# A change to a kernel

A Trainium2 kernel in raw Bass. Each change is traced through the code before it is run; then its result is given, and at the end why.

## The inputs

From the reference program:

~~~python
D_MODEL = 1024
BATCH = 1
SEQ = 256
DEPTH = 1
DEC_BATCH = 1
DEC_SEQ = 4096
PAST_LEN = 512
GRID_W = 64
D_MIX = 1024
W_GRP = 256
HEAD_DIM = 64
N_HEADS_A = W_GRP // HEAD_DIM
WIN_H = 8
WIN_W = 16
CONV_W = 3
N_FOURIER = 4
N_HEADS_D = 4
DK = 64
DV = 64
GATE_RANK = 16
GLA_TAU = 16.0
CHUNK = 64
RMS_EPS = 1e-6
N_IN = 14 * W_GRP + 2 * GATE_RANK
kernel_name = 'hybrid_dit_na_conv_fnet_gla_step'
_drawn_inputs = setup_inputs
def setup_inputs(seed: int = 0) -> dict:
    key = jax.random.key(seed)
    ks = jax.random.split(key, 24)
    nrm = lambda kk, shape, s: jax.random.normal(kk, shape, jnp.float32) * s
    return {
        'x_prompt': nrm(ks[0], (BATCH, SEQ, D_MODEL), 1.0),
        'x_sample': nrm(ks[1], (DEC_BATCH, DEC_SEQ, D_MODEL), 1.0),
        'cache_k': nrm(ks[2], (DEC_BATCH, DEPTH, N_HEADS_A, PAST_LEN, HEAD_DIM), 1.0),
        'cache_v': nrm(ks[3], (DEC_BATCH, DEPTH, N_HEADS_A, PAST_LEN, HEAD_DIM), 1.0),
        'state_gla': nrm(ks[4], (DEC_BATCH, DEPTH, 2, N_HEADS_D, DK, DV), 0.5),
        'c': nrm(ks[5], (DEC_BATCH, D_MODEL), 1.0),
        'c_ctx': nrm(ks[6], (D_MODEL,), 1.0),
        'norm_g': 1.0 + nrm(ks[7], (DEPTH, D_MODEL), 0.02),
        'w_mod': nrm(ks[8], (DEPTH, D_MODEL, 3 * D_MODEL), 0.5 * D_MODEL ** -0.5),
        'b_mod': nrm(ks[9], (DEPTH, 3 * D_MODEL), 0.02),
        'w_in': nrm(ks[10], (DEPTH, D_MODEL, N_IN), D_MODEL ** -0.5),
        'q_norm_g': 1.0 + nrm(ks[11], (DEPTH, HEAD_DIM), 0.02),
        'k_norm_g': 1.0 + nrm(ks[12], (DEPTH, HEAD_DIM), 0.02),
        'rpb': nrm(ks[13], (DEPTH, N_HEADS_A, 2 * WIN_H - 1, 2 * WIN_W - 1), 0.1),
        'conv_w': nrm(ks[14], (DEPTH, CONV_W, W_GRP), CONV_W ** -0.5),
        'gla_up_f': nrm(ks[15], (DEPTH, GATE_RANK, W_GRP), GATE_RANK ** -0.5),
        'gla_bias_f': nrm(ks[16], (DEPTH, W_GRP), 0.1),
        'gla_up_b': nrm(ks[17], (DEPTH, GATE_RANK, W_GRP), GATE_RANK ** -0.5),
        'gla_bias_b': nrm(ks[18], (DEPTH, W_GRP), 0.1),
        'gla_norm_g': 1.0 + nrm(ks[19], (DEPTH, DV), 0.02),
        'w_out': nrm(ks[20], (DEPTH, D_MIX, D_MODEL), D_MIX ** -0.5),
    }
def setup_inputs(seed=0):
    import zlib
    import numpy as np
    out = dict(_drawn_inputs(seed))
    spreads = {}
    factors = {'cache_k': 8.0,
     'cache_v': 8.0,
     'state_gla': 8.0,
     'q_norm_g': 8.0,
     'k_norm_g': 3.13,
     'rpb': 8.0,
     'gla_norm_g': 8.0}
    for name, (base, spread) in spreads.items():
        noise = np.random.default_rng([zlib.crc32(name.encode()), seed]).standard_normal(out[name].shape)
        drawn = base * np.exp(spread * noise) if base else spread * noise
        out[name] = __import__('jax').numpy.asarray(drawn.astype(out[name].dtype))
    for name, factor in factors.items():
        out[name] = (out[name] * factor).astype(out[name].dtype)
    return out
~~~

## The kernel

This version passes the check below. Parts that the changes do not touch are left out, as marked.

~~~python
from contextlib import ExitStack, contextmanager
import numpy as np
import concourse.bass as bass
from concourse import mybir
F32 = mybir.dt.float32
F32R = mybir.dt.float32r
ACT = mybir.ActivationFunctionType
ALU = mybir.AluOpType
AX = mybir.AxisListType
P = 128
DM = 1024
K8 = DM // P
N_PROMPT = 256
N_GRID = 4096
N_TOK = N_GRID + N_PROMPT
GRID_W = 64
ROWS = N_GRID // GRID_W
PAST = 512
W_GRP = 256
HD = 64
NH = 4
WIN_H = 8
WIN_W = 16
# ... lines 24 to 27 left out
LAST = N_TOK // P - 1
# ... lines 29 to 31 left out
R_V, R_G, R_GD, R_VD, R_W = 512, 768, 1024, 1280, 1536
SCAN_W = 1040
QB_R, QB_C, WIN_KR, WIN_KC = 8, 16, 15, 32
COL_BASE = (0, 8, 24, 32)
# ... lines 36 to 39 left out
SKIP = (1, 2)
# ... lines 41 to 44 left out
        def sem(name):
            sems.append(nc.alloc_semaphore(name=name))
            return sems[-1]
# ... lines 48 to 51 left out
def ahead(eng, *values):
    for v in values:
        if not isinstance(v, int):
            eng.compute_val(v)
def kind(t):
    return int(isinstance(t, int) and t >= N_GRID // P)
def tile_pairs(eng, apart=2):
# ... lines 59 to 64 left out
def token_rows(io, sample, prompt, t, j):
    return io[prompt][0, bass.ds((t - N_GRID // P) * P, P), :] if j else io[sample][0, bass.ds(t * P, P), :]
# ... lines 67 to 72 left out
def modulation_stage(nc, io, keep):
    with stage(nc) as (ctx, new_sem):
        sb = lambda name, shape, dt=F32: ctx.enter_context(nc.sbuf_tensor("m_" + name, shape, dt))
        sem = lambda name: new_sem("m_" + name)
        SLOTS = 4
        BLOCKS = 3 * DM // 512
# ... lines 79 to 92 left out
        small_in, idn, silu_c, c_mm, c_sb, rows_mm, rows_sb, scaled, out_done = (
            sem(n) for n in ("small_in", "idn", "silu_c", "c_mm", "c_sb", "rows_mm", "rows_sb", "scaled", "out_done"))
# ... lines 95 to 100 left out
        def _(sp):
            for n, name in enumerate(("c", "c_ctx")):
                src = io[name] if n == 0 else io[name].rearrange("(a n) -> a n", a=1)
# ... lines 104 to 113 left out
        def _(pool):
# ... lines 115 to 122 left out
            for e, c in enumerate((0, 1, 3)):
                for q in range(QB_C):
                    col = c * QB_C + q
                    first = min(max(col - WIN_W // 2, 0), GRID_W - WIN_W)
# ... lines 127 to 189 left out
        last = pe.matmul(out, left_lo(k), right_hi(k), start=False, stop=(k == K8 - 1))
    return last
def weight_pieces(blocks):
    out, at, group = [], 0, 0
# ... lines 194 to 210 left out
def projection_stage(nc, io, keep, which, early=None):
# ... lines 212 to 217 left out
    with stage(nc) as (ctx, new_sem):
        pre = f"p{which}_"
        sb = lambda name, shape, dt=F32: ctx.enter_context(nc.sbuf_tensor(pre + name, shape, dt))
        ps = lambda name, shape: ctx.enter_context(nc.psum_tensor(pre + name, shape, F32))
        sem = lambda name: new_sem(pre + name)
        w_hi = sb("w_hi", [P, K8, width], F32R)
        w_lo = sb("w_lo", [P, K8, width], F32R)
        xr = [sb(f"xr{s}", [P, DM]) for s in range(2)]
# ... lines 226 to 235 left out
        (w_hi_done, w_lo_done, small_in, consts, sq_done, ve_done, rstd_done, diag_done, spread, normed, shifted, hi_done,
         lo_done, mm) = (sem(n) for n in (
# ... lines 238 to 240 left out
        xr_in = [sem(f"xr_in{s}") for s in range(2)]
        xt_in = [sem(f"xt_in{s}") for s in range(2)]
        bank_free = [sem(f"bank_free{g}") for g in range(G)]
        rows_sent = [sem(f"rows_sent{s}") for s in range(2)]
        t_sent = [sem(f"t_sent{s}") for s in range(2)]
        if which == 0:
            rows = [sb(f"rows{s}", [P, R_W]) for s in range(2)]
            w_raw = [sb(f"w_raw{s}", [P, 1024]) for s in range(2)] + [rows[s][:, 0:1024] for s in range(2)]
# ... lines 249 to 251 left out
            ps_q = ps("ps_q", [P, 4, P])
# ... lines 253 to 268 left out
            ps_g = ps("ps_g", [P, 4, P])
# ... lines 270 to 274 left out
        else:
            w_raw = [sb(f"w_raw{s}", [P, 1024]) for s in range(4)]
            rows = [sb(f"rows{s}", [P, 3, W_GRP]) for s in range(2)]
# ... lines 278 to 280 left out
            u_tok = sb("u_tok", [P, W_GRP])
            u_t = sb("u_t", [P, 2, P])
            dft = sb("dft", [P, 2 * P])
# ... lines 284 to 289 stand in the diff
        block = ctx.enter_context(nc.Block())
        FIRST = 2
# ... lines 292 to 305 stand in the diff
                load_turned(t, t, 0)
            for n, (k, nk, c0, wd, a0, _) in enumerate(pieces):
                if n >= 4:
# ... lines 309 to 314 left out
            def send_gla(t):
                tok = t * P
# ... lines 317 to 320 left out
                for d, apart, at in ((0, 512, 1024), (1, 520, 512)):
                    to = io["scan"][d, bass.ds(t, 1)].rearrange("a k n -> (a k) n")
                    for h in range(2):
                        half = slice(h * HD, h * HD + HD)
                        sp.dma_start(to[:, 0:2 * apart].rearrange("k (x n) -> k x n", x=2)[:, :, h * 2 * P:(h + 1) * 2 * P],
                                     turned[half, 2 * d:2 * d + 2, :]).then_inc(gla_sent, 16)
# ... lines 327 to 332 stand in the diff
                keys = slice(row_base(b) * GRID_W, (row_base(b) + WIN_KR) * GRID_W)
                for to, name, p, at in (("q_hi", "qk_hi", 0, queries), ("q_lo", "qk_lo", 0, queries), ("k_hi", "qk_hi", 2, keys), ("k_lo", "qk_lo", 2, keys)):
                    sp.dma_start(early[to][:, :, :].bitcast(F32), io[name][p:p + 2, :, at].rearrange("p k t -> k p t")).then_inc(early_in, 16)
            for t, s, j in token_tiles(sp, FIRST, 4):
                if early and isinstance(t, int) and t == 1:
                    load_early()
# ... lines 339 to 344 stand in the diff
                    load_rows(t + 3, 1 - s, kind(t + 3))
                if more(t, 2):
                    sp.wait_ge(lo_done, t + 1)
                    load_turned(t + 2, s, kind(t + 2))
                if which == 0:
# ... lines 350 to 352 left out
                    sp.dma_start(io["qk_hi"][:, :, bass.ds(tok, P)].rearrange("b p t -> p b t"), qkt[:, :, :].bitcast(F32)).then_inc(t_sent[0], 16)
                    sp.wait_ge(bank_free[G_V], t + 2)
                    sp.wait_ge(bank_free[G_VD], t + 2)
                    sp.dma_start(io["p1"][bass.ds(tok, P), :], rows[s][:, R_V:R_V + P1_W]).then_inc(rows_sent[s], 16)
                    for d in range(2):
                        sp.dma_start(io["kv"][d, bass.ds(tok, P), W_GRP:2 * W_GRP], rows[s][:, R_VD:R_W]).then_inc(rows_sent[s], 16)
                    if j:
                        sp.wait_ge(qk_ready, t + 1)
                        for name, c0 in (("new_cache_k", W_GRP), ("new_cache_v", R_V)):
                            sp.dma_start(io[name][0, 0, :, tok - N_GRID:tok - N_GRID + P, :].rearrange("h s d -> s h d"),
                                         rows[s][:, c0:c0 + W_GRP].rearrange("s (h d) -> s h d", h=NH)).then_inc(cache_out, 16)
# ... lines 364 to 375 stand in the diff
                for s in range(2):
                    sp.wait_ge(t_sent[s], 16 * (LAST + 2))
                    sp.wait_ge(rows_sent[s], 16 + 48 * (LAST // 2 + 1))
# ... lines 379 to 386 stand in the diff
        def _(pool):
            pool.memset(half_pow[:, :], -0.5).then_inc(consts, 1)
            pool.memset(eps[:, 0:1], DM * EPS).then_inc(consts, 1)
            pool.memset(eps[:, 1:9], HD * EPS).then_inc(consts, 1)
            pool.memset(ones[:, :], 1.0).then_inc(consts, 1)
            pool.wait_ge(consts, 4)
            if which == 1:
                pool.memset(zero[:, :], 0.0).then_inc(consts, 1)
                pool.wait_ge(consts, 5)
                for row in (0, N_GRID + 1, N_TOK + 2):
                    pool.dma_start(io["conv_u"][row:row + 1, :], zero[:, :]).then_inc(zero_out, 16)
            else:
                pool.memset(up[:, :, :], 0.0).then_inc(consts, 1)
                pool.memset(reset[:, :], 1.0).then_inc(consts, 1)
                pool.wait_ge(consts, 6)
                pool.memset(aug[2 * RANK:2 * RANK + 1, :], 1.0).then_inc(consts, 1)
                pool.wait_ge(consts, 7)
                pool.memset(reset[:, :].rearrange("p (c t) -> p c t", t=HD)[:, :, 0:1], 0.0).then_inc(consts, 1)
# ... lines 405 to 434 left out
            for t, s, j in token_tiles(pool, FIRST, 2):
                if which == 0 and not (isinstance(t, int) and t == 0):
# ... lines 437 to 439 left out
                if which == 0:
# ... lines 441 to 448 left out
            if which == 0:
                keys(LAST)
        @block.scalar
        def _(act):
            if which == 0:
                act.dma_start(gqk[:, 0:HD], io["q_norm_g"].broadcast_to([P, HD])).then_inc(small_in, 16)
# ... lines 455 to 460 stand in the diff
                act.sem_inc(qkt_sb, 1)
                act.preload_act_table_set("natural_log_exp_and_others")
            else:
                act.sem_inc(dft_sb, 1)
            def square(t, s):
                act.wait_ge(xr_in[s], (t - s) * 8 + 16)
                if not isinstance(t, int) or t > 1:
                    act.wait_ge(ve_done, t - 1)
                act.activation(xr[s][:, :], xr[s][:, :], ACT.Square, accum_out=ss[s][:, :]).then_inc(sq_done, 1)
            def high(t, s):
                act.wait_ge(mm, t * G + G)
                act.wait_ge(shifted, t + 1)
                act.activation(h_hi[s][:, :, :], xt[s][:, :, :], ACT.Copy).then_inc(hi_done, 1)
# ... lines 474 to 480 left out
            def decays(t):
# ... lines 482 to 489 left out
                for d, end, order in ((0, HD - 1, 1), (1, 0, -1)):
                    last = act.activation(dec[:, d, :].rearrange("k (a n) -> k a n", a=2), grow[:, d, :].rearrange("k (a n t) -> k a n t", a=2, t=HD)[:, :, ::order, end], ACT.Copy)
# ... lines 492 to 494 left out
            def keep_keys(t):
# ... lines 496 to 498 left out
                act.activation(ke_rows, ps_g[:, :, :].rearrange("p a b -> p (a b)"), ACT.Copy).then_inc(ke_sb, 1)
            square(0, 0)
            square(1, 1)
            for n, (k, nk, c0, wd, a0, _) in enumerate(pieces):
# ... lines 503 to 505 left out
                act.activation(w_hi[:, k:k + nk, a0:a0 + wd], w_raw[n % 4][:, 0:nk * wd].rearrange("p (k n) -> p k n", k=nk),
                               ACT.Copy).then_inc(w_hi_done, 1)
            act.wait_ge(w_lo_done, len(pieces))
            for t, s, j in token_tiles(act, FIRST, 2):
                if more(t, 2):
                    square(t + 2, s)
                done, stored = (t - s) * 8 + 16, (t - s) * 24 + 16
                if which == 0:
                    act.wait_ge(mm, mm_at(t, G_QK))
                    act.wait_ge(qk_ss, t + 1)
                    act.activation(squares[:, :], ps_m[G_QK][:, :], ACT.Square).then_inc(qk_sq, 1)
                    act.wait_ge(rows_sent[s], stored)
                    act.wait_ge(mm, mm_at(t, G_V))
                    act.activation(rows[s][:, R_V:R_G], ps_m[G_V][:, 0:W_GRP], ACT.Copy)
# ... lines 520 to 525 left out
                    act.wait_ge(t_sent[0], t * 16 + 16)
                    act.activation(qkt[:, :, :], ps_q[:, :, :], ACT.Copy).then_inc(qkt_sb, 1)
                    act.activation(rows[s][:, R_G:R_GD], ps_m[G_V][:, W_GRP:512], ACT.Silu).then_inc(bank_free[G_V], 1)
                    act.wait_ge(mm, mm_at(t, G_VD))
                    act.activation(rows[s][:, R_VD:R_W], ps_m[G_VD][:, 0:W_GRP], ACT.Copy)
                    act.activation(rows[s][:, R_GD:R_VD], ps_m[G_VD][:, W_GRP:512], ACT.Silu).then_inc(bank_free[G_VD], 1)
# ... lines 532 to 536 left out
                    act.activation(dq[:, :, :].rearrange("k a c -> k (a c)"), ps_g[:, :, :].rearrange("p a b -> p (a b)"), ACT.Copy).then_inc(dq_sb, 1)
                    decays(t)
                else:
                    stored = (t - s) * 16 + 16
                    act.wait_ge(mm, mm_at(t, 0))
                    act.activation(u_tok[:, :], ps_m[0][:, 0:W_GRP], ACT.Copy).then_inc(u_done, 1)
                    act.wait_ge(rows_sent[s], stored)
# ... lines 544 to 554 stand in the diff
        @block.tensor
        def _(pe):
            pe.sem_inc(mm, 2 * G)
            def spread_norm(t, s):
# ... lines 559 to 561 left out
                pe.matmul(ps_r[:, s, :], ones[:, :], diag[s][:, :], start=True, stop=True).then_inc(spread, 1)
            def turn_keys(t):
                pe.wait_ge(ke_done, 2 * t + 2)
                pe.wait_ge(dq_sb, t + 1)
# ... lines 566 to 573 stand in the diff
            for t, s, j in token_tiles(pe, FIRST, 2):
                pe.wait_ge(lo_done, t + 1)
                first = isinstance(t, int) and t == 0
                def group(g):
                    a, b = starts[g], starts[g + 1]
                    pe.wait_ge(w_lo_done, sum(1 for p in pieces if p[5] <= g))
                    if which == 0 and g == G_A:
                        if not first:
# ... lines 582 to 585 left out
                    if b - a < P:
                        product(pe, ps_m[g][0:b - a, 0:P], lambda k: w_hi[:, k, a:b], lambda k: w_lo[:, k, a:b],
                                lambda k: h_hi[s][:, k, :], lambda k: h_lo[s][:, k, :]).then_inc(mm, 1)
                        return
                    product(pe, ps_m[g][:, 0:b - a], lambda k: h_hi[s][:, k, :], lambda k: h_lo[s][:, k, :],
                            lambda k: w_hi[:, k, a:b], lambda k: w_lo[:, k, a:b]).then_inc(mm, 1)
# ... lines 592 to 595 left out
                if which == 0:
                    if not first:
# ... lines 598 to 602 left out
                    for b in range(4):
                        last = pe.transpose(ps_q[:, b, :], rows[s][:, b * P:(b + 1) * P], keep["ident"][:, :])
# ... lines 605 to 610 left out
                    pe.wait_ge(bank_free[G_QKD], t + 2)
                    if not first:
                        pe.wait_ge(ke_sb, t)
                    for b in range(4):
# ... lines 615 to 620 stand in the diff
                    last.then_inc(u_mm, 1)
                    group(2)
                    pe.wait_ge(u_sb, t + 1)
                    pe.wait_ge(dft_sb, t + 1)
# ... lines 625 to 627 left out
            if which == 0:
                turn_keys(LAST)
        @block.vector
        def _(dve):
            for s in range(2):
                dve.sem_inc(rows_sent[s], 16)
            if which == 0:
                for q in range(2):
# ... lines 636 to 644 stand in the diff
                dve.tensor_tensor(xt[s][:, :, :], xt[s][:, :, :], ps_r[:, s, :].unsqueeze(1).broadcast_to([P, K8, P]), ALU.mult).then_inc(normed, 1)
                dve.wait_ge(normed, t + 1)
                for k in range(K8):
# ... lines 648 to 667 left out
            if which == 0:
                dve.wait_ge(small_in, 32)
# ... lines 670 to 676 left out
                dve.wait_ge(consts, 8)
            for t, s, j in token_tiles(dve, FIRST, 2):
                if which == 0:
# ... lines 680 to 686 left out
                    dve.wait_ge(rows_sent[s], (t - s) * 24 + 16)
# ... lines 688 to 695 left out
                    dve.wait_ge(mm, mm_at(t, G_A))
                    dve.tensor_copy(aug[0:2 * RANK, :], ps_m[G_A][0:2 * RANK, 0:P]).then_inc(aug_done, 1)
                    dve.wait_ge(mm, mm_at(t, G_QKD))
# ... lines 699 to 736 left out
def attention_scan_stage(nc, io, keep, early):
# ... lines 738 to 743 left out
    GRID_T = N_GRID // P
    BLOCKS = ROWS // QB_R
    BQ = QB_R * GRID_W
    BK = WIN_KR * GRID_W
    LAST_STEP = STEPS - 1
    with stage(nc) as (ctx, new_sem):
        sb = lambda name, shape, dt=F32: ctx.enter_context(nc.sbuf_tensor("a_" + name, shape, dt))
        sem = lambda name: new_sem("a_" + name)
        two = lambda name, shape, dt=F32: [sb(f"{name}{s}", shape, dt) for s in range(2)]
# ... lines 753 to 769 left out
        sums = sb("sums", [P, 2, 2])
# ... lines 771 to 819 left out
        def _(sp):
            def load_keys(jb, b, kb, low):
                tok, n = (N_GRID, N_PROMPT) if b is None else (key_at(b) * GRID_W, BK)
                sp.dma_start((k_lo if low else k_hi)[kb][:, :, 0:n].bitcast(F32),
                             io["qk_lo" if low else "qk_hi"][2:4, :, bass.ds(tok, n)].rearrange("p k t -> k p t")).then_inc(k_in[kb], 16)
            def load_queries(jb, b, kb):
                tok, n = (N_GRID, N_PROMPT) if b is None else (b * BQ, BQ)
                for to, name in ((q_hi, "qk_hi"), (q_lo, "qk_lo")):
                    sp.dma_start(to[kb][:, :, 0:n].bitcast(F32), io[name][0:2, :, bass.ds(tok, n)].rearrange("p k t -> k p t")).then_inc(q_in[kb], 16)
            def load_values(i, b, c):
# ... lines 830 to 834 left out
                for m in range(4):
                    tok = (key_at(b) + 4 * m) * GRID_W + COL_BASE[c]
                    if isinstance(b, int):
                        src = io["p1"][(key_at(b) + 4 * m) * GRID_W:(key_at(b) + 4 * m + 4) * GRID_W, P1_V:P1_G]
                    else:
                        src = io["p1"][bass.ds((key_at(b) + 4 * m) * GRID_W, 4 * GRID_W), P1_V:P1_G]
# ... lines 841 to 849 left out
            def load_bias(e, b):
                for q in range(QB_R):
                    r = b * QB_R + q
                    first = min(max(r - WIN_H // 2, 0), ROWS - WIN_H)
# ... lines 854 to 906 left out
                        sp.dma_start(io["od"][d, bass.ds(tile_of(d, i - 1) * P, P), :], od_sb[1 - c % 2][:, d, :]).then_inc(od_sent[1 - c % 2], 16)
            sp.wait_ge(od_done, STEPS)
            for d in DIRS:
                sp.dma_start(io["od"][d, bass.ds(tile_of(d, LAST_STEP) * P, P), :], od_sb[LAST_STEP % 2][:, d, :]).then_inc(od_sent[LAST_STEP % 2], 16)
# ... lines 911 to 984 left out
        def _(act):
# ... lines 986 to 1022 left out
            first = (0, 0, BLOCKS - 1, 0, 0)
# ... lines 1024 to 1044 left out
        def _(pe):
            def scores(local, context):
                todo = []
                if local[0] and local[0][2] is not None:
                    (i, jb, b, c, kb), h = local
                    rows, m = head_rows(h), h // 2
                    keys = lambda k: k[rows, m, :].rearrange("k (r x) -> k r x", x=GRID_W)[:, :, COL_BASE[c]:COL_BASE[c] + WIN_KC]
                    todo.append((ps_w[h % 2][:, 0:N_WIN], q_hi_t[c % 2][rows, m, :], q_lo_t[c % 2][rows, m, :], keys(k_hi[kb]), keys(k_lo[kb])))
                if context[0]:
                    (i, jb, b, c, kb), h = context
                    rows, m = head_rows(h), h // 2
# ... lines 1056 to 1144 left out
            first = (0, 0, BLOCKS - 1, 0, 0)
# ... lines 1146 to 1165 left out
        def _(dve):
# ... lines 1167 to 1169 left out
            def maxima(tile, h):
# ... lines 1171 to 1173 left out
                if b is None:
                    dve.tensor_reduce(neg_m[:, p:p + 1], ps_c[p][:, 0:N_PROMPT], AX.X, ALU.max, negate=True).then_inc(max_done, 1)
# ... lines 1176 to 1197 left out
            def second_update(i):
                dve.wait_ge(new_set, i + 1)
                if isinstance(i, int) and i == GRID_T - 1:
# ... lines 1201 to 1203 left out
            first = (0, 0, BLOCKS - 1, 0, 0)
            dve.wait_ge(clear, 4)
            dve.wait_ge(mask_set, 2)
            maxima(first, 0)
            maxima(first, 1)
            for tile in query_tiles(dve):
                i, jb, b, c, kb = tile
                for h in range(NH):
# ... lines 1212 to 1220 left out
                    cols = N_PROMPT if b is None else WIN_P
# ... lines 1222 to 1225 left out
                        first_update(i)
                    elif h == 3:
                        second_update(i)
# ... lines 1229 to 1301 stand in the diff
                    for j in range(2):
# ... lines 1303 to 1346 stand in the diff
    with stage(nc) as (ctx, new_sem):
        sb = lambda name, shape, dt=F32: ctx.enter_context(nc.sbuf_tensor("o_" + name, shape, dt))
        sem = lambda name: new_sem("o_" + name)
        two = lambda name, shape, dt=F32: [sb(f"{name}{s}", shape, dt) for s in range(2)]
        w_hi = sb("w_hi", [P, K8, DM], F32R)
        w_lo = sb("w_lo", [P, K8, DM], F32R)
        stage_w = [sb(f"stage_w{s}", [P, 2, 512]) for s in range(4)]
        gate = sb("gate", [P, 2, DM])
# ... lines 1355 to 1359 left out
        x = two("x", [P, DM])
        ya = two("ya", [P, W_GRP])
        g_ad = two("g_ad", [P, 2, W_GRP])
        gbc = two("gbc", [P, 2, W_GRP])
        yc = two("yc", [P, W_GRP])
        od = two("od", [P, 2, W_GRP])
# ... lines 1366 to 1376 left out
        y_hi = two("y_hi", [P, K8, P], F32R)
        y_lo = two("y_lo", [P, K8, P], F32R)
        gx = two("gx", [P, DM])
        y = two("y", [P, DM])
        ps_t = [ctx.enter_context(nc.psum_tensor(f"o_ps_t{b}", [P, 4, P], F32)) for b in range(2)]
        ps_y = [[ctx.enter_context(nc.psum_tensor(f"o_ps_y{s}{h}", [P, 512], F32)) for h in range(2)] for s in range(2)]
        w_in = [sem(f"w_in{s}") for s in range(4)]
        w_hi_done, w_lo_done, small_in, taps_in, gn_in, gn_done, pow_set = (
            sem(n) for n in ("w_hi_done", "w_lo_done", "small_in", "taps_in", "gn_in", "gn_done", "pow_set"))
# ... lines 1386 to 1390 left out
        mm, gated, added = sem("mm"), sem("gated"), sem("added")
        sent = [sem(f"sent{s}") for s in range(2)]
        block = ctx.enter_context(nc.Block())
        @block.sync
        def _(sp):
            def load_mix(t, s):
                j = kind(t)
                tok = t * P
                sp.dma_start(ya[s][:, :], io["ya"][bass.ds(tok, P), :]).then_inc(mix_in[s], 16)
                sp.dma_start(g_ad[s][:, :, :], io["p1"][bass.ds(tok, P), P1_G:P1_W].rearrange("t (a c) -> t a c", a=2)).then_inc(mix_in[s], 16)
                sp.dma_start(gbc[s][:, :, :], io["gates_bc"][bass.ds(tok, P), :].rearrange("t (a c) -> t a c", a=2)).then_inc(mix_in[s], 16)
                sp.dma_start(yc[s][:, :], io["yc"][bass.ds(tok, P), :]).then_inc(mix_in[s], 16)
# ... lines 1403 to 1512 left out
        def _(dve):
# ... lines 1514 to 1550 left out
            dve.wait_ge(small_in, 32)
            for t, s, j in tile_pairs(dve):
                prepare_next(low, t, s)
                dve.wait_ge(x_in[s], (t - s) * 8 + 16)
                for h in range(2):
# ... lines 1556 to 1558 left out
                    dve.wait_ge(mm, t * 2 + h + 5)
                    dve.wait_ge(added, t * 2 + h + 1)
                    dve.tensor_tensor(gx[s][:, cols], ps_y[s][h][:, :], gate[:, j, cols], ALU.mult).then_inc(gated, 1)
                    dve.wait_ge(gated, t * 2 + h + 5)
                    dve.wait_ge(sent[s], (t - s) * 8 + 16)
                    dve.tensor_tensor(y[s][:, cols], gx[s][:, cols], x[s][:, cols], ALU.add).then_inc(added, 1)
def build(nc, io):
    with ExitStack() as ctx:
        sb = lambda name, shape: ctx.enter_context(nc.sbuf_tensor(name, shape, F32))
        keep = {"ident": sb("ident", [P, P]), "mod": sb("mod", [P, 2, K8, 2])}
        modulation_stage(nc, io, keep)
        projection_stage(nc, io, keep, 0)
        with ExitStack() as inner:
            first = lambda name, cols: inner.enter_context(nc.sbuf_tensor(name, [P, 2, cols], F32R))
            early = {"k_hi": first("k_hi0", WIN_KR * GRID_W), "k_lo": first("k_lo0", WIN_KR * GRID_W),
                     "q_hi": first("q_hi0", QB_R * GRID_W), "q_lo": first("q_lo0", QB_R * GRID_W)}
# ... lines 1575 to 1578 left out
def dft_tables():
    wave = lambda a, b, n: 2 * np.pi * ((np.outer(a, b) % n) / n)
    r = np.arange(64)
    s64, sg = 64 ** -0.5, 8.0
    eye2 = np.eye(2)
    dft64 = np.concatenate([np.kron(eye2, np.cos(wave(r, r, 64)) / sg), np.kron(eye2, -np.sin(wave(r, r, 64)) / sg)], 1)
    c, s = np.cos(wave(r, r, 64)) * s64, np.sin(wave(r, r, 64)) * s64
    first = np.block([[c, -s], [s, c]])
    second = np.zeros((128, 64, 64))
    for k1 in range(64):
        ph = wave(r, k1 + 64 * r, N_GRID)
        second[:64, k1], second[64:, k1] = np.cos(ph) * s64, np.sin(ph) * s64
    n = np.arange(N_PROMPT)
    ph = wave(n, n, N_PROMPT)
    whole = np.stack([np.cos(ph), np.sin(ph)]) * N_PROMPT ** -0.5
    return {"dft64": dft64, "dft_first": first, "dft_second": second, "dft_whole": whole}
NAMES = ["x_prompt", "x_sample", "cache_k", "cache_v", "state_gla", "c", "c_ctx", "norm_g", "w_mod", "b_mod",
         "w_in", "q_norm_g", "k_norm_g", "rpb", "conv_w", "gla_up_f", "gla_bias_f", "gla_up_b", "gla_bias_b",
         "gla_norm_g", "w_out"]
OUTPUTS = [("y_prompt", (1, N_PROMPT, DM)), ("y_sample", (1, N_GRID, DM)), ("new_cache_k", (1, 1, NH, N_PROMPT, HD)),
# ... lines 1599 to 1606 stand in the diff
    nc = bacc.Bacc("TRN2", target_bir_lowering=False, num_devices=1)
    arrays, io = {}, {}
    for name in NAMES:
        arrays["in_" + name] = np.ascontiguousarray(inputs[name])
# ... lines 1611 to 1616 stand in the diff
    for name, a in arrays.items():
        io[name[3:]] = nc.dram_tensor(name, a.shape, F32, kind="ExternalInput").ap()
    for name, shape in OUTPUTS:
        io[name] = nc.dram_tensor("out_" + name, shape, F32, kind="ExternalOutput").ap()
    for name, shape in SCRATCH:
        io[name] = nc.dram_tensor("s_" + name, shape, F32, kind="Internal").ap()
    build(nc, io)
    got = run_bass_kernel_spmd(nc, [arrays], core_ids=[0]).results[0]
    return tuple(got["out_" + name] for name, _ in OUTPUTS)
~~~

## The check

Each version is built for the chip and then run in the instruction-level simulator with its race detector on. The run must end, and the outputs must be finite and agree with the reference within bounds. A version can fail by a data race, a semaphore race, a deadlock, NaN or inf, wrong values, a read of memory that it has not written, or a refusal by the build. The simulator fills memory that was never written with NaN and refuses most reads of bytes that still belong to an earlier tile. The race detector takes semaphore waits and drains, with what follows from them, as order. Queue order serves between TensorE's matmuls and transposes, except in the row-tile case below; on another engine it does not order a compute instruction's write after an earlier compute instruction's read, whatever the distance. It also counts as data races, when nothing orders them, two engines on one PSUM bank and 32-partition quadrant, reads included; two matmuls from different row tiles of one tiling mode into one bank and quadrant; and two Pool instructions in which different Q7 cores both read or both write the same 16 partitions, the cores being counted from each operand's start partition. A wait on an engine's compute instruction covers its earlier compute instructions. Most reads of SBUF or PSUM bytes last written under another tensor's name are refused, padding included.

## Change 1, to the kernel above

~~~diff
--- before.py
+++ after.py
@@ -284,6 +284,12 @@
             g_sb = [sb(f"g_sb{s}", [P, 2, W_GRP]) for s in range(2)]
             ps_u = ps("ps_u", [P, 2, P])
             ps_g = ps("ps_g", [P, 2, 2, P])
+            table = sb("table", [P, 2, P])
+            y_sb = [sb(f"y_sb{s}", [P, 2, W_GRP]) for s in range(2)]
+            ps_y = ps("ps_y", [P, 2, W_GRP])
+            y_mm, y_done = sem("y_mm"), sem("y_done")
+            y_sent = [sem(f"y_sent{s}") for s in range(2)]
+            g_sent = sem("g_sent")
             u_done, u_mm, u_sb, dft_mm, dft_sb, hg_done, rows_done, zero_out = (
                 sem(n) for n in ("u_done", "u_mm", "u_sb", "dft_mm", "dft_sb", "hg_done", "rows_done", "zero_out"))
             early_in = sem("early_in")
@@ -292,14 +298,15 @@
         SENDS = 9 * 16
         def mm_at(t, n):
             return t * G + n + 1 + 2 * G
+        GRID_T = N_GRID // P
         def more(t, n):
             return not (isinstance(t, int) and t + n > LAST)
         @block.sync
         def _(sp):
             def load_rows(t, s, j):
-                sp.dma_start(xr[s][:, :], token_rows(io, "x_sample", "x_prompt", t, j)).then_inc(xr_in[s], 16)
+                sp.dma_start(xr[s][:, :], token_rows(io, "x_columns" if which else "x_sample", "x_prompt", t, j)).then_inc(xr_in[s], 16)
             def load_turned(t, s, j):
-                src = io["x_prompt_t"][t - N_GRID // P:t - N_GRID // P + 1] if j else io["x_sample_t"][bass.ds(t, 1)]
+                src = io["x_prompt_t"][t - N_GRID // P:t - N_GRID // P + 1] if j else io["x_columns_t" if which else "x_sample_t"][bass.ds(t, 1)]
                 sp.dma_start(xt[s][:, :, :], src.rearrange("a p k t -> (a p) k t")).then_inc(xt_in[s], 16)
             for t in range(2):
                 load_rows(t, t, 0)
@@ -327,6 +334,10 @@
                         sp.dma_start(to[:, at + 4 * h:at + 4 * h + 4], dec[half, d, :]).then_inc(gla_sent, 16)
                 sp.dma_start(io["kv"][:, bass.ds(tok, P), 0:W_GRP].rearrange("d s c -> s d c"),
                              ke_rows.rearrange("s (d c) -> s d c", d=2)).then_inc(gla_sent, 16)
+            def send_columns(t, s):
+                sp.wait_ge(y_done, t + 1)
+                for r in range(2):
+                    sp.dma_start(io["y1"][r, bass.ds(2 * t, 2)].rearrange("b k c -> k b c"), y_sb[s][64 * r:64 * r + 64, :, :]).then_inc(y_sent[s], 16)
             def load_early():
                 b = ROWS // QB_R - 1
                 queries = slice(b * QB_R * GRID_W, (b + 1) * QB_R * GRID_W)
@@ -339,6 +350,8 @@
                 tok = t * P
                 if which == 0:
                     ahead(sp, (t - 1) * P * (2 * W_GRP * 4), (t - 1) * (HD * SCAN_W * 4), tok * (2 * W_GRP * 4))
+                if which == 1:
+                    ahead(sp, t - 1, (t - 1) * (2 * 64 * W_GRP * 4), t * (2 * W_GRP * 4), t * (4 * W_GRP * 4))
                 ahead(sp, t + 1, t + 2, tok * 4, tok * (P1_W * 4), tok * (4 * W_GRP), (t + 3) * (P * DM * 4), (t + 2) * (P * DM * 4))
                 if more(t, 3):
                     sp.wait_ge(sq_done, t + 2)
@@ -364,12 +377,21 @@
                     sp.wait_ge(qkl_sb, t + 2)
                     sp.dma_start(io["qk_lo"][:, :, bass.ds(tok, P)].rearrange("b p t -> p b t"), qkl[:, :, :].bitcast(F32)).then_inc(t_sent[1], 16)
                 else:
-                    sp.wait_ge(dft_sb, t + 2)
-                    sp.dma_start(io["g"][:, bass.ds(tok, P), :].rearrange("r t c -> t r c"), g_sb[s][:, :, :]).then_inc(t_sent[s], 16)
+                    if not (isinstance(t, int) and (t == 0 or t > GRID_T)):
+                        send_columns(t - 1, 1 - s)
+                    if j:
+                        sp.wait_ge(dft_sb, t + 2)
+                        sp.dma_start(io["g"][:, tok - N_GRID:tok - N_GRID + P, :].rearrange("r t c -> t r c"), g_sb[s][:, :, :]).then_inc(g_sent, 16)
                     sp.wait_ge(bank_free[0], t + 2)
                     sp.wait_ge(bank_free[1], t + 2)
-                    sp.dma_start(io["conv_u"][bass.ds(tok + SKIP[j], P), :], rows[s][:, 0, :]).then_inc(rows_sent[s], 16)
-                    sp.dma_start(io["gates_bc"][bass.ds(tok, P), :], rows[s][:, 1:3, :].rearrange("t a c -> t (a c)")).then_inc(rows_sent[s], 16)
+                    gates = rows[s][:, 1:3, :].rearrange("t a c -> t (a c)")
+                    if j:
+                        sp.dma_start(io["conv_u"][tok + SKIP[j]:tok + SKIP[j] + P, :], rows[s][:, 0, :]).then_inc(rows_sent[s], 16)
+                        sp.dma_start(io["gates_bc"][tok:tok + P, :], gates).then_inc(rows_sent[s], 16)
+                    else:
+                        columns = lambda a: a.rearrange("(a b) c -> b a c", b=GRID_W)[bass.ds(2 * t, 2)]
+                        sp.dma_start(columns(io["conv_u"][SKIP[j]:SKIP[j] + N_GRID, :]), rows[s][:, 0, :]).then_inc(rows_sent[s], 16)
+                        sp.dma_start(columns(io["gates_bc"][0:N_GRID, :]), gates).then_inc(rows_sent[s], 16)
             if which == 0:
                 send_gla(LAST)
                 sp.wait_ge(gla_sent, SENDS * (LAST + 1))
@@ -379,8 +401,9 @@
                 sp.wait_ge(cache_out, 64)
             else:
                 for s in range(2):
-                    sp.wait_ge(t_sent[s], 16 * (LAST // 2 + 2))
+                    sp.wait_ge(y_sent[s], 32 * (GRID_T // 2))
                     sp.wait_ge(rows_sent[s], 16 + 32 * (LAST // 2 + 1))
+                sp.wait_ge(g_sent, 32)
                 sp.wait_ge(zero_out, 48)
                 sp.wait_ge(early_in, 4 * 16)
         @block.gpsimd
@@ -455,6 +478,8 @@
                 act.dma_start(gqk[:, 4 * HD:5 * HD], io["k_norm_g"].broadcast_to([P, HD])).then_inc(small_in, 16)
             else:
                 act.dma_start(dft[:, :], io["dft64"]).then_inc(small_in, 16)
+                for z in range(2):
+                    act.dma_start(table[64 * z:64 * z + 64, :, :], io["dft_first"].rearrange("(r a) n -> a r n", r=2)).then_inc(small_in, 16)
             for g in range(G):
                 act.sem_inc(bank_free[g], 1)
             if which == 0:
@@ -544,11 +569,17 @@
                     act.activation(rows[s][:, 2, :], ps_m[0][:, W_GRP:512], ACT.Silu).then_inc(bank_free[0], 1)
                     if more(t, 1):
                         high(t + 1, 1 - s)
+                    if not (isinstance(t, int) and (t == 0 or t > GRID_T)):
+                        act.wait_ge(y_mm, t)
+                        if not isinstance(t, int) or t > 2:
+                            act.wait_ge(y_sent[1 - s], (t - 2) * 16 + (1 - s) * -16 + 16)
+                        act.activation(y_sb[1 - s][:, :, :], ps_y[:, :, :], ACT.Copy).then_inc(y_done, 1)
                     act.wait_ge(mm, mm_at(t, 2))
                     act.activation(h_b[:, :], ps_m[2][:, 0:W_GRP], ACT.Copy)
                     act.activation(silu_g[:, :], ps_m[2][:, W_GRP:512], ACT.Silu).then_inc(bank_free[2], 1)
                     act.wait_ge(dft_mm, t + 1)
-                    act.wait_ge(t_sent[s], done)
+                    if not isinstance(t, int) or t > 1:
+                        act.wait_ge(y_mm, t - 1)
                     act.activation(g_sb[s][:, :, :].rearrange("t r (f c) -> t f r c", f=2), ps_g[:, :, :, :], ACT.Copy).then_inc(dft_sb, 1)
             if which == 0:
                 keep_keys(LAST)
@@ -566,8 +597,17 @@
                 for b in range(4):
                     last = pe.transpose(ps_g[:, b, :], ke[:, b // 2, (b % 2) * P:(b % 2) * P + P], keep["ident"][:, :])
                 last.then_inc(ke_mm, 1)
+            def first_step(t, s):
+                pe.wait_ge(dft_sb, t + 2)
+                if not isinstance(t, int) or t:
+                    pe.wait_ge(y_done, t)
+                for r in range(2):
+                    for z in range(2):
+                        half = slice(64 * z, 64 * z + 64)
+                        last = pe.matmul(ps_y[:, z, :], table[half, r, :], g_sb[s][half, r, :], start=(r == 0), stop=(r == 1))
+                last.then_inc(y_mm, 1)
             spread_norm(0, 0)
-            pe.wait_ge(small_in, 32 if which == 0 else 16)
+            pe.wait_ge(small_in, 32 if which == 0 else 48)
             if which == 0:
                 pe.wait_ge(up_in, 64)
                 pe.wait_ge(consts, 8)
@@ -615,6 +655,8 @@
                         last = pe.transpose(ps_g[:, b, :], dq_rows[:, b * P:(b + 1) * P], keep["ident"][:, :])
                     last.then_inc(dq_mm, 1)
                 else:
+                    if not (isinstance(t, int) and (t == 0 or t > GRID_T)):
+                        first_step(t - 1, 1 - s)
                     pe.wait_ge(u_done, t + 1)
                     for f in range(2):
                         last = pe.transpose(ps_u[:, f, :], u_tok[:, f * P:(f + 1) * P], keep["ident"][:, :])
@@ -636,9 +678,6 @@
                     dve.sem_inc(t_sent[q], 16)
                 dve.sem_inc(qk_ss, 1)
                 dve.sem_inc(qkl_sb, 1)
-            else:
-                for s in range(2):
-                    dve.sem_inc(t_sent[s], 16)
             def norm(t, s, j):
                 dve.wait_ge(xt_in[s], (t - s) * 8 + 16)
                 dve.wait_ge(spread, t + 1)
@@ -1229,73 +1268,46 @@
                     ahead_tile, ahead_h = units_ahead(tile, h, 2)
                     if ahead_tile:
                         maxima(ahead_tile, ahead_h)
-def fourier_groups(eng):
-    with eng.Fori(1, 3) as n:
-        for s in range(4):
-            yield n * 4 - 4 + s, s
 def fourier_stage(nc, io, keep):
-    GW = 8
-    BANKS = GW // 2
+    GROUPS = 8
+    BANKS = 6
     SLOTS = 4
     with stage(nc) as (ctx, new_sem):
         sb = lambda name, shape, dt=F32: ctx.enter_context(nc.sbuf_tensor("f_" + name, shape, dt))
         sem = lambda name: new_sem("f_" + name)
-        first = sb("first", [P, P])
-        second = [sb(f"second{s}", [P, GW, 64]) for s in range(SLOTS)]
-        gx = [sb(f"gx{s}", [P, GW, W_GRP]) for s in range(SLOTS)]
-        yx = [sb(f"yx{s}", [P, GW, W_GRP]) for s in range(SLOTS)]
+        second = sb("second", [P, 64, 64])
+        mid = sb("mid", [P, 64, W_GRP])
+        yx = [sb(f"yx{s}", [P, 4, W_GRP]) for s in range(SLOTS)]
         whole = sb("whole", [P, 2, 2, N_PROMPT])
         gp = sb("gp", [P, 2, 2, W_GRP])
         yp = sb("yp", [P, 2, W_GRP])
         ps = [ctx.enter_context(nc.psum_tensor(f"f_ps{b}", [P, 2, W_GRP], F32)) for b in range(BANKS)]
         ps_p = ctx.enter_context(nc.psum_tensor("f_psp", [P, 2, W_GRP], F32))
-        consts, gp_in = sem("consts"), sem("gp_in")
-        slot_in = [[sem(f"in{q}{s}") for s in range(SLOTS)] for q in range(2)]
-        mm = [sem(f"mm{q}") for q in range(2)]
-        by_act = [sem(f"by_act{q}") for q in range(2)]
-        by_dve = [sem(f"by_dve{q}") for q in range(2)]
-        sent = [[sem(f"sent{q}{s}") for s in range(SLOTS)] for q in range(2)]
+        gp_in = sem("gp_in")
+        group_in = [sem(f"group_in{i}") for i in range(GROUPS)]
+        filled = sem("filled")
+        freed = [sem("freed_act"), sem("freed_dve")]
+        sent = [sem(f"sent{s}") for s in range(SLOTS)]
         yp_mm, yp_sb, yp_sent = sem("yp_mm"), sem("yp_sb"), sem("yp_sent")
         block = ctx.enter_context(nc.Block())
+        yv = io["yc"][0:N_GRID, :].rearrange("(k2 k1) c -> k2 k1 c", k1=64)
+        def evict(copy, n):
+            return copy(yx[n // 2 % SLOTS][:, n % 2 * 2:n % 2 * 2 + 2, :], ps[n % BANKS][:, :, :])
         @block.sync
         def _(sp):
-            sp.dma_start(first[:, :], io["dft_first"]).then_inc(consts, 16)
-            gv = io["g"][:, 0:N_GRID, :].rearrange("r (a b) c -> r a b c", b=64)
-            for i, s in fourier_groups(sp):
-                ahead(sp, i * BANKS + BANKS, i * (GW * W_GRP * 4))
-                sp.wait_ge(mm[0], i * BANKS + BANKS)
+            for i in range(GROUPS):
                 for r in range(2):
-                    sp.dma_start(gx[s][64 * r:64 * r + 64, :, :], gv[r, :, bass.ds(i * GW, GW), :]).then_inc(slot_in[0][s], 16)
+                    sp.dma_start(mid[64 * r:64 * r + 64, 8 * i:8 * i + 8, :], io["y1"][r, :, 8 * i:8 * i + 8, :]).then_inc(group_in[i], 16)
+                sp.dma_start(second[:, 8 * i:8 * i + 8, :], io["dft_second"][:, 8 * i:8 * i + 8, :]).then_inc(group_in[i], 16)
             for s in range(SLOTS):
-                sp.wait_ge(sent[0][s], 48)
-            yv = io["y1"].rearrange("(r k) b c -> r b k c", r=2)
-            for i, s in fourier_groups(sp):
-                ahead(sp, i * BANKS + BANKS, i * (GW * W_GRP * 4 * 64), i * (GW * 64 * 4))
-                sp.wait_ge(mm[1], i * BANKS + BANKS)
-                for r in range(2):
-                    sp.dma_start(gx[s][64 * r:64 * r + 64, :, :], yv[r, :, bass.ds(i * GW, GW), :]).then_inc(slot_in[1][s], 16)
-                sp.dma_start(second[s][:, :, :], io["dft_second"][:, bass.ds(i * GW, GW), :]).then_inc(slot_in[1][s], 16)
+                sp.wait_ge(sent[s], 32 * (GROUPS // SLOTS))
         @block.gpsimd
         def _(pool):
             for r in range(2):
-                pool.dma_start(gp[:, r, :, :], io["g"][r, N_GRID:N_TOK, :].rearrange("(j p) c -> p j c", p=P)).then_inc(gp_in, 16)
+                pool.dma_start(gp[:, r, :, :], io["g"][r].rearrange("(j p) c -> p j c", p=P)).then_inc(gp_in, 16)
                 pool.dma_start(whole[:, r, :, :], io["dft_whole"][r].rearrange("(j p) k -> p j k", p=P)).then_inc(gp_in, 16)
         @block.tensor
         def _(pe):
-            for q in range(2):
-                pe.sem_inc(mm[q], SLOTS * BANKS)
-            pe.wait_ge(consts, 16)
-            for q in range(2):
-                for i, s in fourier_groups(pe):
-                    pe.wait_ge(slot_in[q][s], (i - s) * (4 * (2 + q)) + 16 * (2 + q))
-                    for n in range(BANKS):
-                        pe.wait_ge((by_act, by_dve)[n % 2][q], i * (BANKS // 2) + n // 2 + 1)
-                        if q == 0:
-                            last = pe.matmul(ps[n][:, :, :], first[:, :], gx[s][:, 2 * n:2 * n + 2, :], start=True, stop=True)
-                        else:
-                            for k in range(2):
-                                last = pe.matmul(ps[n][0:64, k, :], second[s][:, 2 * n + k, :], gx[s][:, 2 * n + k, :], start=True, stop=True)
-                        last.then_inc(mm[q], 1)
             pe.wait_ge(gp_in, 64)
             for kc in range(2):
                 for r in range(2):
@@ -1303,44 +1315,40 @@
                         last = pe.matmul(ps_p[:, kc, :], whole[:, r, j, kc * P:(kc + 1) * P], gp[:, r, j, :],
                                          start=(r == 0 and j == 0), stop=(r == 1 and j == 1))
             last.then_inc(yp_mm, 1)
+            for n in range(2 * GROUPS):
+                if n % 2 == 0:
+                    pe.wait_ge(group_in[n // 2], 48)
+                if n >= BANKS:
+                    pe.wait_ge(freed[n % 2], (n - BANKS) // 2 + 1)
+                for j in range(2):
+                    for z in range(2):
+                        k1 = 8 * (n // 2) + 4 * z + n % 2 * 2 + j
+                        last = pe.matmul(ps[n % BANKS][64 * z:64 * z + 64, j, :], second[:, k1, :], mid[:, k1, :], start=True, stop=True)
+                last.then_inc(filled, 1)
         @block.scalar
         def _(act):
-            for q in range(2):
-                act.sem_inc(by_act[q], BANKS // 2)
-                for s in range(SLOTS):
-                    act.sem_inc(sent[q][s], 16)
-            for q in range(2):
-                rows = slice(0, P if q == 0 else 64)
-                for i, s in fourier_groups(act):
-                    act.wait_ge(sent[q][s], (i - s) * 4 + 16)
-                    for n in range(0, BANKS, 2):
-                        act.wait_ge(mm[q], i * BANKS + n + SLOTS * BANKS + 1)
-                        act.activation(yx[s][rows, 2 * n:2 * n + 2, :], ps[n][rows, :, :], ACT.Copy).then_inc(by_act[q], 1)
-                    act.wait_ge(by_act[q], i * (BANKS // 2) + BANKS)
-                    act.wait_ge(by_dve[q], i * (BANKS // 2) + BANKS)
-                    if q == 0:
-                        act.dma_start(io["y1"][:, bass.ds(i * GW, GW), :], yx[s][:, :, :]).then_inc(sent[q][s], 16)
-                    else:
-                        act.dma_start(io["yc"][0:N_GRID, :].rearrange("(k2 k1) c -> k2 k1 c", k1=64)[:, bass.ds(i * GW, GW), :],
-                                      yx[s][rows, :, :]).then_inc(sent[q][s], 16)
+            copy = lambda to, src: act.activation(to, src, ACT.Copy)
             act.wait_ge(yp_mm, 1)
             act.activation(yp[:, :, :], ps_p[:, :, :], ACT.Copy).then_inc(yp_sb, 1)
             act.wait_ge(yp_sb, 1)
             act.dma_start(io["yc"][N_GRID:N_TOK, :].rearrange("(j p) c -> p j c", p=P), yp[:, :, :]).then_inc(yp_sent, 16)
+            for i in range(GROUPS):
+                act.wait_ge(filled, 2 * i + 1)
+                if i >= SLOTS:
+                    act.wait_ge(sent[i % SLOTS], 32 * (i // SLOTS))
+                evict(copy, 2 * i).then_inc(freed[0], 1)
+                act.wait_ge(freed[0], i + 1)
+                act.wait_ge(freed[1], i + 1)
+                for z in range(2):
+                    act.dma_start(yv[:, 8 * i + 4 * z:8 * i + 4 * z + 4, :], yx[i % SLOTS][64 * z:64 * z + 64, :, :]).then_inc(sent[i % SLOTS], 16)
             act.wait_ge(yp_sent, 16)
-            for s in range(SLOTS):
-                act.wait_ge(sent[1][s], 48)
         @block.vector
         def _(dve):
-            for q in range(2):
-                dve.sem_inc(by_dve[q], BANKS // 2)
-            for q in range(2):
-                rows = slice(0, P if q == 0 else 64)
-                for i, s in fourier_groups(dve):
-                    dve.wait_ge(sent[q][s], (i - s) * 4 + 16)
-                    for n in range(1, BANKS, 2):
-                        dve.wait_ge(mm[q], i * BANKS + n + SLOTS * BANKS + 1)
-                        dve.tensor_copy(yx[s][rows, 2 * n:2 * n + 2, :], ps[n][rows, :, :]).then_inc(by_dve[q], 1)
+            for i in range(GROUPS):
+                dve.wait_ge(filled, 2 * i + 2)
+                if i >= SLOTS:
+                    dve.wait_ge(sent[i % SLOTS], 32 * (i // SLOTS))
+                evict(dve.tensor_copy, 2 * i + 1).then_inc(freed[1], 1)
 def output_stage(nc, io, keep):
     PIECES = [(h, m) for h in range(2) for m in range(K8 // 2)]
     LOADS = 9
@@ -1599,8 +1607,8 @@
            ("new_cache_v", (1, 1, NH, N_PROMPT, HD)), ("new_state_gla", (1, 1, 2, NH, HD, HD))]
 SCRATCH = [("mod", (2, DM)), ("p1", (N_TOK, P1_W)), ("qk_hi", (4, P, N_TOK)), ("qk_lo", (4, P, N_TOK)), ("scan", (2, N_TOK // P, HD, SCAN_W)),
            ("kv", (2, N_TOK, 2 * W_GRP)), ("btab", (3, NH, QB_C, 2 * WIN_H - 1, WIN_KC)), ("conv_u", (N_TOK + 3, W_GRP)),
-           ("gates_bc", (N_TOK, 2 * W_GRP)), ("g", (2, N_TOK, W_GRP)), ("ya", (N_TOK, W_GRP)),
-           ("y1", (P, 64, W_GRP)), ("yc", (N_TOK, W_GRP)), ("od", (2, N_TOK, W_GRP))]
+           ("gates_bc", (N_TOK, 2 * W_GRP)), ("g", (2, N_PROMPT, W_GRP)), ("ya", (N_TOK, W_GRP)),
+           ("y1", (2, 64, 64, W_GRP)), ("yc", (N_TOK, W_GRP)), ("od", (2, N_TOK, W_GRP))]
 def kernel(**inputs):
     import concourse.bacc as bacc
     from concourse.bass_utils import run_bass_kernel_spmd
@@ -1611,6 +1619,9 @@
     for name in ("x_sample", "x_prompt"):
         tiles = inputs[name][0].reshape(-1, P, K8, P).transpose(0, 3, 2, 1)
         arrays["in_" + name + "_t"] = np.ascontiguousarray(tiles)
+    by_column = inputs["x_sample"][0].reshape(ROWS, GRID_W, DM).transpose(1, 0, 2)
+    arrays["in_x_columns"] = np.ascontiguousarray(by_column.reshape(1, N_GRID, DM))
+    arrays["in_x_columns_t"] = np.ascontiguousarray(by_column.reshape(-1, P, K8, P).transpose(0, 3, 2, 1))
     arrays["in_cache_k_t"] = np.ascontiguousarray(inputs["cache_k"][0, 0].transpose(2, 0, 1))
     for name, table in dft_tables().items():
         arrays["in_" + name] = np.ascontiguousarray(table.astype(np.float32))
~~~

### Trace

1. Diff in order.
 - Projection 1 gains SBUF `table`, `y_sb[2]`; PSUM `ps_y` [P,2,256]; semaphores `y_mm`, `y_done`, `y_sent[2]`, `g_sent`.
 - `GRID_T` = 32; tile loads take `x_columns` and `x_columns_t` when `which` is 1.
 - SP: `send_columns` writes `y1`; extra `ahead` values; `g` is sent for prompt tiles only; `conv_u` and `gates_bc` are stored through a column view; the final waits change.
 - ACT: two `table` loads on `small_in`; `ps_y` is copied to `y_sb`; the guard on `g_sb` becomes `y_mm`.
 - PE: `first_step` into `ps_y`; the `small_in` wait becomes 48; a call for tile t-1 is added in the loop.
 - DVE: the `t_sent` seeds go.
 - Fourier stage: the first pass goes; `second`, `mid`, six banks, column-split matmuls, new semaphores.
 - Scratch shapes of `g` and `y1` change; the host adds column-ordered inputs.

2. Column order of the inputs. `by_column` is [64 columns, 64 rows, 1024], so tile t holds columns 2t and 2t+1, each 64 rows. The stores use `"(a b) c -> b a c"` with `bass.ds(2 * t, 2)`, giving [2,64,256] for `conv_u` and [2,64,512] for `gates_bc`, against a 128-partition tile in the same order. Tile 0 writes columns 0 and 1, tile 16 writes 32 and 33, tile 31 writes 62 and 63. Prompt tiles have j=1 and are ints, so the plain slices hold. The mapping is consistent.

3. `table`. `dft_first` is [128,128]; `"(r a) n -> a r n"` gives [64,2,128]. It is loaded to partitions 0-63 and 64-127. With the `dft` load, `small_in` reaches 3*16 = 48, which is what PE waits for. All rows of both halves are written before use.

4. `g_sb` reuse. Does ACT overwrite `g_sb[s]` while `first_step` still reads it? At tile t, `act.wait_ge(y_mm, t - 1)` means steps 0..t-2 have finished, and step t-2 read this slot. For t=2 it waits 1, for t=16 it waits 15, and for t=33 it waits 32, covering step 31. For t=0 and 1 there is no earlier reader. That wait closes the reuse. The prompt tiles 32 and 33 use separate slots, and SP sends each after `dft_sb` >= t+2.

5. `y_sb` reuse and counts. At iteration t ACT fills slot 1-s for tile t-1. At t=3 (s=1) the wait is `y_sent[0]` >= 16+0+16 = 32, both sends of tile 0. At t=4 (s=0) it is `y_sent[1]` >= 32-16+16 = 32, tile 1. At the dynamic t=2 it is 0, and slot 1 has no earlier tile. At t=32 it is `y_sent[1]` >= 480, the fifteen earlier tiles of that slot. The final wait is 32*16 = 512 on each slot. These agree.

6. Could the new chain hang? In PE's iteration t, `first_step(t - 1, 1 - s)` waits `dft_sb` >= t+1. `act.sem_inc(dft_sb, 1)` seeds one and tiles 0..t-1 add t, giving t+1. It waits `y_done` >= t-1, supplied by ACT's iteration t-1. ACT's `y_mm` >= t is supplied by this same PE call, before `group(2)`, and it needs nothing later from ACT. At t=32 the call covers tile 31, and at t=33 it is skipped. The printed cycle unwinds.

7. Operands of `first_step`. The lines are `for r in range(2): for z in range(2):` and `pe.matmul(ps_y[:, z, :], table[half, r, :], g_sb[s][half, r, :], start=(r == 0), stop=(r == 1))`. The stationary operand is 64 partitions by 128 columns, the moving one 64 by 256, and the output 128 by 256 F32, which is legal in size. For z=0 the contraction rows are 0-63; for z=1 they are 64-127. So these are 64-row tiles at row positions 0 and 64 of one tiling mode. The issue order is (r0,z0), (r0,z1), (r1,z0), (r1,z1).

8. Where do those outputs land? `ps_y` is 2*256*4 = 2048 bytes per partition, one bank's worth. z=0 takes bytes 0-1023 and z=1 takes bytes 1024-2047, over all four quadrants. Is anything put between (r0,z0) and (r0,z1)? The only waits, on `dft_sb` and `y_done`, precede the whole loop, and the only increment follows the last matmul. The Trainium skill's PSUM page says different row tiles may not access one PSUM bank at the same time and that software must order them; its measured case raised a collision error. In-order PE issue is not accepted by the check as order across row tiles. This conflict is present in the first call, for tile 0, and in all 32 calls. It rests on `ps_y` filling an aligned bank: the hidden allocations before it are `ps_m` and `ps_r`, while `ps_u` (1 KiB) and `ps_g` (2 KiB) are visible. A bank-sized tensor set across two banks would be needed to escape.

9. Accumulation in the same bank. Does the interleaving also disturb the sums? (r0,z0) has `start`, sets bits for columns 0-255. (r0,z1) has `start` and, by the skill's PSUM page, clears the bits of the entire 2 KiB bank on the written quadrants. (r1,z0), without `start`, finds clear bits at columns 0-255 and overwrites. So the even column keeps only its r=1 term, and the real-part term is lost. z=1's pair adds correctly. That gives finite but wrong `y1` for half the grid columns. On the chip, by the skill's PSUM page, it shows up only when outputs are compared.

10. Fourier stage. `mid` is loaded from `y1[r, :, 8i:8i+8, :]`, partition = column b, then k1. `send_columns` writes `y1[r, 2t:2t+2]` with k on partitions and b next, matching [r,b,k,c]. SP's final `y_sent` waits in the projection cover all the writes. Each group adds 3*16 = 48 to `group_in[i]`, as PE waits.

11. Fourier matmuls: `ps[n % BANKS][64 * z:64 * z + 64, j, :]` with K=128. These are column tiles at output partitions 0 and 64, not row tiles, so the z pair uses disjoint quadrants. Every matmul has start and stop, so clearing bits loses nothing between j=0 and j=1. At n=6 PE waits `freed[0]` >= 1, at n=15 `freed[1]` >= 5, each the reader of n-6. Six banks plus `ps_p` are seven.

12. Fourier output. For n=0, k1 is 0,1 (z=0) and 4,5 (z=1); for n=1, 2,3 and 6,7. The DMA sends `yx` partitions 64z.. to `yv` columns 8i+4z..+4, consistent. Slot reuse at i=4 waits `sent[0]` >= 32, the two DMAs of group 0, on both ACT and DVE. ACT waits `freed[1]` before sending. SBUF there is 16+64+16+4+4+2 = 106 KiB, well inside.

13. Ranking. The row-tile conflict of step 8 arises on the first grid tile, on every schedule, because no wait separates the two matmuls; the race detector meets it during the run. The cleared bits of step 9 would give wrong values on the chip even if the conflict were not reported. The forecast is a data race in `ps_y`, with wrong values as the runner-up.

Verdict before the run: it fails with a data race (chance of passing: 4 in 100).

### Result

The version failed with a data race.

~~~text
PsumBankConflict: PSUM bank conflict (core 0): PE WRITE(p1_ps_y) and the earlier PE WRITE(p1_ps_y) both use PSUM bank 6, partitions 0-31, and nothing orders them: the earlier instruction is PE instruction #4858 and engine PE is only synchronized with PE instructions through #4808. PSUM collision: two Tensor Engine matmuls from different row tiles (stationary operands at SBUF partitions 0 and 64, tiling mode 64x128) write the same PSUM bank quadrant (partitions 0-127 and 0-127) without ordering. The PE array runs different row tiles of one tiling mode concurrently; on trn2 this is NRT error 1004 (PSUM_COLLISION) at 4 or more fp32 columns per matmul and silently wrong sums at 1-2 columns.
Prior Instruction I-3905 :  PE Matmult wait:S[p1_dft_sb]>=2 out=[dt.float32@p1_ps_y_set:[[512, 128], [1, 256]]] in=[dt.float32@p1_g_sb0_set:[[512, 64], [1, 256]], dt.float32@p1_table_set:[[256, 64], [1, 128]]] start_tensor_calc=True stop_tensor_calc=False tile_size=(64, 128) tile_position=(0, 0) 
Current Instruction I-3906 :  PE Matmult out=[dt.float32@p1_ps_y_set+256:[[512, 128], [1, 256]]] in=[dt.float32@p1_g_sb0_set+32768:[[512, 64], [1, 256]], dt.float32@p1_table_set+16384:[[256, 64], [1, 128]]] start_tensor_calc=True stop_tensor_calc=False tile_size=(64, 128) tile_position=(64, 0) 
~~~

## Trying a fix

Step 8 found this: instructions #4858 (I-3906, row tile 64) and I-3905 (row tile 0) both write `p1_ps_y`, bank 6. The repair tried here is a completed-matmul wait between row tiles; making `z` the outer loop needs one per call and also mends step 9's cleared bits.

~~~diff
--- before.py
+++ after.py
@@ -288,5 +288,5 @@
             y_sb = [sb(f"y_sb{s}", [P, 2, W_GRP]) for s in range(2)]
             ps_y = ps("ps_y", [P, 2, W_GRP])
-            y_mm, y_done = sem("y_mm"), sem("y_done")
+            y_mm, y_done, y_half = sem("y_mm"), sem("y_done"), sem("y_half")
             y_sent = [sem(f"y_sent{s}") for s in range(2)]
             g_sent = sem("g_sent")
@@ -602,8 +602,11 @@
                 if not isinstance(t, int) or t:
                     pe.wait_ge(y_done, t)
-                for r in range(2):
-                    for z in range(2):
-                        half = slice(64 * z, 64 * z + 64)
+                for z in range(2):
+                    half = slice(64 * z, 64 * z + 64)
+                    for r in range(2):
                         last = pe.matmul(ps_y[:, z, :], table[half, r, :], g_sb[s][half, r, :], start=(r == 0), stop=(r == 1))
+                    if z == 0:
+                        last.then_inc(y_half, 1)
+                        pe.wait_ge(y_half, t + 1)
                 last.then_inc(y_mm, 1)
             spread_norm(0, 0)
~~~

Tile t gives `y_half` its increment t+1, so the wait orders both z=0 matmuls before z=1. The next call's `y_done` wait orders z=1 before its z=0. Each sum finishes before another `start` clears the bank's bits. The new risks are one semaphore and a dynamic wait value; a fault in the column-ordered stores or the new Fourier pass may have been hidden. Chance of passing: 85 in 100.

The patched version passed the check.

The pass confirms that the wait orders the row tiles; the patched version was not run on a chip. It cures the fault and gives up the overlap between them. The reordered loops and the wait were not tested separately. A separate bank per z would be another cure, if one is free. The text before the patch says "#4858 (I-3906, row tile 64)"; the message gives #4858 to the earlier instruction, which is I-3905, row tile 0.

## Why change 1 failed

The deciding rule, in the message and in the Trainium skill's PSUM page, is that different row tiles of one tiling mode may not write one bank and quadrant at the same time, and software must order them. Before the change the first pass used `first[:, :]` over all 128 partitions, so there was a single row tile.

The fault is not only the simulator's: the skill page measures a collision at 4 or more fp32 columns, and these have 256.

The trace in hindsight. The forecast was right, by the real cause: step 8 decided it, with step 7's row positions. Step 8's doubt about the bank is settled by the message; that step had rested on left-out allocations. Step 9's second fault, the cleared bits, follows from the skill page and was not run alone, as the race stopped the run first; the patched version lacks it, since the z=0 sum ends before z=1's `start`. The pass also bears out in the simulator the counts of steps 4 to 6 and 10 to 12.

To carry over. When a change splits a contraction over partition halves, so that matmuls become different row tiles of one tiling mode, check that no two such row tiles' outputs share a PSUM bank and quadrant, or that a semaphore wait or an explicit drain orders the writes. Check too whether interleaved accumulation groups share a bank and quadrant, because the second `start` clears the first group's bits.
